# A change to a kernel

A Trainium2 kernel in Tile. Each change is traced through the code before it is run; then its result is given, and at the end why.

## The inputs

From the reference program:

~~~python
D_MODEL = 1024
BATCH = 1
SEQ = 512
DEPTH = 2
GRID_W = 64
CTX_LEN = 256
N_MIXERS = 2
N_FNET_LAYERS = (DEPTH + 1) // 2
N_RWKV_LAYERS = DEPTH // 2
N_VRES_LAYERS = N_RWKV_LAYERS - 1
FNET_GROUPS = 4
FNET_GROUP_DIM = D_MODEL // FNET_GROUPS
HEAD_SIZE = 64
N_HEADS = D_MODEL // HEAD_SIZE
D_DECAY_LORA = 64
D_AAA_LORA = 64
D_MV_LORA = 32
D_GATE_LORA = 128
N_DIRS = 2
N_EXPERTS = 16
D_EXPERT = 1024
CAPACITY_FACTOR = 2
NORM_EPS = 1e-6
LNX_EPS = 64e-5
CHUNK = 128
D_MIX = D_MODEL
GMLP_HEADS = 4
GMLP_HEAD_DIM = 64
GMLP_W = GMLP_HEADS * GMLP_HEAD_DIM
SSD_HEADS = 6
SSD_HEAD_DIM = 64
SSD_W = SSD_HEADS * SSD_HEAD_DIM
SSD_GROUPS = 2
SSD_STATE = 64
SSD_CONV = 4
SSD_XBC = SSD_W + 2 * SSD_GROUPS * SSD_STATE
MLA_HEADS = 6
MLA_NOPE = 64
MLA_ROPE = 32
MLA_V = 64
MLA_W = MLA_HEADS * MLA_V
MLA_Q_RANK = 384
MLA_KV_RANK = 256
ROPE_BASE = 10000.0
D_FF = 4 * D_MODEL
EPS = 1e-6
IN_WIDTHS = (2 * GMLP_W, SSD_W, SSD_XBC, SSD_HEADS, MLA_Q_RANK, MLA_KV_RANK, MLA_ROPE)
def setup_inputs(seed=0):
    out = dict(first_inputs(seed))
    for name, value in second_inputs(seed + 1).items():
        if name != "x":
            out[name + "_2"] = value
    return out
def setup_inputs(seed=0):
    import zlib
    import numpy as np
    out = dict(_drawn_inputs(seed))
    spreads = {}
    factors = {'ada_b': 3.055,
     'fnet_bo': 8.0,
     'rw_w1': 3.51,
     'rw_w2': 3.481,
     'rw_lnx_b': 8.0,
     'gmlp_v_norm_g_2': 8.0,
     'gmlp_b_s_2': 8.0,
     'ssd_conv_b_2': 2.832,
     'ssd_norm_g_2': 4.084,
     'mla_q_norm_g_2': 8.0,
     'mla_kv_norm_g_2': 8.0,
     'final_norm_g_2': 2.816}
    for name, (base, spread) in spreads.items():
        noise = np.random.default_rng([zlib.crc32(name.encode()), seed]).standard_normal(out[name].shape)
        drawn = base * np.exp(spread * noise) if base else spread * noise
        out[name] = __import__('jax').numpy.asarray(drawn.astype(out[name].dtype))
    for name, factor in factors.items():
        out[name] = (out[name] * factor).astype(out[name].dtype)
    return out
~~~

## The kernel

This version passes the check below. Parts that the changes do not touch are left out, as marked.

~~~python
import math
from contextlib import ExitStack, contextmanager
import numpy as np
import concourse.bass as bass
import concourse.tile as tile
from concourse import mybir
from concourse._compat import with_exitstack
F32 = mybir.dt.float32
F32R = mybir.dt.float32r
AF = mybir.ActivationFunctionType
ALU = mybir.AluOpType
AX = mybir.AxisListType
P = 128
D = 1024
KD = 8
T = 512
# ... lines 17 to 46 left out
    reset = np.broadcast_to((np.arange(768) % 64 != 0)[None], (P, 768))
    blk = (p[:, None] // 64 == p[None] // 64)
    heads = (p[:, None] // 64 == np.arange(64)[None])
    out["k_rw"] = np.concatenate([reset] + masks + [blk, heads], axis=1).astype(np.float32)
    half = 16
    inv_freq = np.power(np.float32(10000.0), -np.arange(half, dtype=np.float32) / np.float32(half)).astype(np.float32)
    ang = (np.arange(T, dtype=np.float32)[None, :] * inv_freq[:, None]).astype(np.float32)
    c, s = np.cos(ang), np.sin(ang)
    out["k_rope"] = np.concatenate([c, c, -s, s] * 2)
    e = np.arange(16)[:, None]
    out["k_sel"] = np.concatenate([p[None] // 64 - e, np.array([1, 3, 0, 2])[p[None] // 32] - e], axis=1).astype(np.float32)
    return {k: np.ascontiguousarray(v, dtype=np.float32) for k, v in out.items()}
_VECTORS = [
    [("c", 8), ("c_ctx", 8), ("norm_g", 32), ("fnet_bo", 8), ("final_g", 8)],
    [("ada_b", 96), ("norm_mix_g_2", 16), ("norm_mlp_g_2", 16)],
    [("final_norm_g_2", 8), ("ssd_norm_g_2", 6), ("gmlp_v_norm_g_2", 4), ("mla_q_norm_g_2", 6),
     ("mla_kv_norm_g_2", 4), ("ssd_conv_w_2", 40), ("ssd_conv_b_2", 10)],
    [("rw_mix", 48), ("rw_w0", 16), ("rw_a0", 16), ("rw_kk", 8), ("rw_ka", 8), ("rw_rk", 8), ("rw_lnx_b", 8)],
]
def _layouts(a):
    out = {"vectors": np.zeros((4, P, P), np.float32)}
    for g, names in enumerate(_VECTORS):
        rows = np.concatenate([np.asarray(a[n]).reshape(-1, P) for n, _ in names])
        out["vectors"][g, :len(rows)] = rows
    for name, t in (("x", T), ("ctx", TC)):
        out[name + "_rev"] = a[name][0][[t // 2] + list(range(t - 1, t // 2, -1))]
    rows = []
    for g in range(0, D, 256):
        rows += list(range(g, g + P + 1)) + list(range(g + 255, g + P, -1))
    out["fnet_wo_rows"] = a["fnet_wo"][0][rows]
    cols = list(range(2182, 2214)) + list(range(2198, 2214)) + list(range(2182, 2198)) + list(range(1536, 1542))
    out["w_in_rest"] = np.asarray(a["w_in_2"])[:, :, cols].reshape(2, KD, P, 70).transpose(0, 2, 1, 3)
    return {k: np.ascontiguousarray(v) for k, v in out.items()}
# ... lines 80 to 86 stand in the diff
    MIXB = dict(nb=2, a=3, mo=1, b=2)
    MIXS = dict(n=4, wr=3, ws=2, a=12, h=16, c=10, m=6, b=20, g=8)
    def __init__(self, ctx, tc, I):
        self.ctx, self.tc, self.nc, self.I = ctx, tc, tc.nc, I
        self.cp = ctx.enter_context(tc.tile_pool(name="cp", bufs=1))
        self.n = self.nsplit = 0
        self.stream = None
    def nm(self, s):
        self.n += 1
        return f"{s}_{self.n}"
    @contextmanager
    def psum(self, nb, **tags):
        with self.tc.tile_pool(name=self.nm("ps"), reuse_waits="tile", bufs=8, space=bass.MemoryType.PSUM) as ps:
            self.ps, self.NB = ps, dict(tags, ps=nb)
            yield
    @contextmanager
    def slab(self, n, wr=WR, ws=WS, **rings):
        with self.tc.tile_pool(name=self.nm("wp"), bufs=1, reuse_waits="tile") as wp, self.tc.tile_pool(name=self.nm("sl"), bufs=n, reuse_waits="tile") as sl:
            self.wp, self.sl, self.wr, self.ws, self.rings = wp, sl, wr, ws, dict(rings, u=n)
            yield
    def small(self, shape):
        return self.sl.tile(list(shape), F32, name=self.nm("s"), tag="s", bufs=12)
    def u(self, shape=(P, T), dt=F32, name="u", tag=None):
        tag = tag or self.stream
        tag = tag if tag in self.rings else "u"
        return self.sl.tile(list(shape), dt, name=self.nm(name), tag=tag, bufs=self.rings[tag])
    def ur(self, shape=(P, T), tag=None):
        return self.u(shape, F32R, "r", tag)
    def bank(self, tag=None, bufs=None):
        if bufs is None:
            tag = tag or self.stream
            tag = tag if tag in self.NB else "ps"
            bufs = self.NB[tag]
        return self.ps.tile([P, 512], F32, name=self.nm("b" + tag), tag=tag, bufs=bufs)
    def wraw(self, ap, k, n):
        t = self.wp.tile([P, k, n], F32, name=self.nm("wr"), tag="wr", bufs=self.wr)
        self.nc.sync.dma_start(t, ap)
        return t
    def wpair(self, shape):
        return [self.wp.tile(shape, F32R, name=self.nm(tag), tag=tag, bufs=self.ws) for tag in ("wh", "wl")]
# ... lines 127 to 141 left out
    def dense(self, W, n0, n1, moves, evac, K=D, between=None, w=DW):
        for _ in self.dense_blocks(W, n0, n1, moves, evac, K, w):
            if between is not None:
                between()
    def dense_blocks(self, W, n0, n1, moves, evac, K=D, w=DW):
# ... lines 147 to 149 left out
        for c0 in range(n0, n1, w):
            c1 = min(c0 + w, n1)
            js = list(range(0, c1 - c0, P))
            qs = [[self.bank("ps") for _ in moves] for _ in js]
            for k0 in range(0, kk, kn):
                k1 = min(k0 + kn, kk)
                hi, lo = self.wsplit(self.wraw(Wv[:, k0:k1, c0:c1], k1 - k0, c1 - c0))
                for jj, j0 in enumerate(js):
                    j1 = min(j0 + P, c1 - c0)
                    for i, (xs, t) in enumerate(moves):
                        self.mm3(qs[jj][i][:j1 - j0, :t], [(hi[:, k - k0, j0:j1], lo[:, k - k0, j0:j1], xs[k][0], xs[k][1]) for k in range(k0, k1)],
                                 start=k0 == 0, stop=k1 == kk)
            for jj, j0 in enumerate(js):
                m = min(P, c1 - c0 - j0)
                for i, (xs, t) in enumerate(moves):
                    evac(i, (c0 + j0 - n0) // P, qs[jj][i][:m, :t], m)
            yield
    def mm3(self, q, parts, start=True, stop=True):
        nc = self.nc
        n = len(parts)
        for k, (wh, wl, xh, xl) in enumerate(parts):
# ... lines 171 to 173 left out
    def setup(self):
        nc, I, cp = self.nc, self.I, self.cp
# ... lines 176 to 191 left out
        for g, names in enumerate(_VECTORS):
            rows = sum(r for _, r in names)
# ... lines 194 to 200 left out
        nc, I, cp = self.nc, self.I, self.cp
# ... lines 202 to 219 left out
    def ada_prep(self):
# ... lines 221 to 228 left out
        self.ada = [[None] * 6 for _ in range(2)]
    def ada_cols(self, layer, js, engines):
# ... lines 231 to 233 left out
        for j in js:
            qt = self.bank("ad")
            for h in range(2):
# ... lines 237 to 245 left out
                row = self.sl.tile([4, 512], F32, name=self.nm("ar"), tag="ar", bufs=1)
# ... lines 247 to 251 left out
            a4 = self.sl.tile([P, KD, 4], F32, name=self.nm("a4"), tag="a4", bufs=1)
            nc.vector.tensor_copy(a4, qt[:, :32].rearrange("p (k c) -> p k c", c=4))
            r = self.cp.tile([P, KD, 2], F32, name=self.nm("ada"))
# ... lines 255 to 262 left out
    def mod_vec(self, layer, which, s):
        nc = self.nc
        sc = self.ada[layer][3 * which + 1][:, :, s]
        sh = self.ada[layer][3 * which][:, :, s]
        g = self.V["norm_g"][:, (layer * 2 + which) * 8:(layer * 2 + which) * 8 + 8]
        A = self.cp.tile([P, KD], F32, name=self.nm("modA"))
        nc.vector.tensor_scalar_add(A, sc, 1.0)
        nc.vector.tensor_mul(A, A, g)
        B = self.cp.tile([P, KD], F32, name=self.nm("modB"))
# ... lines 272 to 279 left out
    def rsqrt(self, x, pool):
        nc = self.nc
        I32 = mybir.dt.int32
        y, w = [pool.tile(list(x.shape), F32, name=self.nm("nr"), tag="nr", bufs=4) for _ in range(2)]
# ... lines 284 to 311 left out
    def fold_in(self, src, rev, t):
        raw = []
        for a in range(t // 256):
            for s in (src, rev):
                raw.append([self.u() for _ in range(2)])
# ... lines 317 to 319 left out
    def fold(self, raw, t):
# ... lines 321 to 329 left out
        out = [[] for _ in range(n // 2)]
# ... lines 331 to 354 left out
    def dft_tokens(self, E, t, tb, odd):
# ... lines 356 to 358 left out
        for k in range(KD):
            h, ks = k // 4, slice(k % 4 * P, k % 4 * P + P)
            if t > 256:
                o = [self.u() for _ in range(2)]
# ... lines 363 to 380 left out
    def dft_h(self, G, g, A, B, t):
        nc = self.nc
        H = []
        for k in (2 * g, 2 * g + 1):
            ak = A[:, k:k + 1]
            g0 = self.small([P, 1])
            nc.vector.scalar_tensor_tensor(g0, G[k][0][:, 0:1], ak, B[:, k:k + 1], op0=ALU.mult, op1=ALU.add)
            H.append([])
            for v in range(2):
                hi, lo = self.pair([P, t])
                self.split(hi, lo, G[k][v], ak)
# ... lines 392 to 396 left out
    def dft_features(self, H, t, cs):
        nc = self.nc
        qs = [self.bank()[:, :t] for _ in range(2)]
        for v in range(2):
            self.mm3(qs[v], [(cs[0][:, k, v * P:v * P + P], cs[1][:, k, v * P:v * P + P], *H[k][v]) for k in range(2)])
        for i, (k, hl) in enumerate(((0, 0), (0, 1), (1, 0), (1, 1))):
            nc.tensor.matmul(qs[1][0:1], cs[0][:, k, P:P + 1], H[k][0][hl], start=i == 0, stop=i == 3, skip_group_check=True)
        e, d = self.u()[:, :t], self.u()[:, :t]
        nc.scalar.activation(e, qs[0], AF.Copy)
        nc.vector.tensor_sub(d, e, qs[1])
        nc.vector.tensor_add(e, e, qs[1])
# ... lines 408 to 412 left out
    def fnet_out(self, streams, F, between):
        nc = self.nc
        g1 = [self.ada[0][2][:, :, s] for s in range(2)]
        gb = [self.cp.tile([P, KD], F32, name=self.nm("gb")) for _ in range(2)]
# ... lines 417 to 424 left out
    def fnet(self, streams):
        I = self.I
# ... lines 427 to 435 left out
        E = self.fold(raw[0], T)
# ... lines 437 to 439 left out
        G = [self.dft_tokens(E, T, tbs[0], odd)]
        tbs.append([[self.table(v) for v in a] for a in tb[1]])
        cs = self.table(cs)
        E = self.fold(raw[1], TC)
        self.take(jobs, 2)
        G.append(self.dft_tokens(E, TC, tbs[1], odd))
# ... lines 446 to 450 left out
        mods = [self.mod_fold(s, t) for s, (_, t) in enumerate(streams)]
        H = self.dft_h(G[0], 0, *mods[0], T)
        for i, (s, g) in enumerate(steps):
            nxt = None
            if i < 7:
                s1, g1 = steps[i + 1]
                nxt = self.dft_h(G[s1], g1, *mods[s1], streams[s1][1])
# ... lines 458 to 464 left out
    def route(self, layer, s, x, t, out):
        nc, I = self.nc, self.I
# ... lines 467 to 517 left out
        slot, one = self.u([16, t]), self.u([16, t])
        nc.gpsimd.memset(one, 1.0)
        nc.vector.tensor_tensor_scan(slot, one, mask, 0.0, op0=ALU.mult, op1=ALU.add)
# ... lines 521 to 528 left out
        hx = [[[self.ur() for _ in range(2)] for _ in range(nt)] for _ in range(2)]
# ... lines 530 to 535 left out
        out[s] = dict(hx=hx, aff=aff, slot=slot, slotT=slotT, t=t, nt=nt, x=x)
# ... lines 537 to 542 left out
    def moe(self, layer, streams, st):
        nc, tc, I = self.nc, self.tc, self.I
# ... lines 545 to 605 left out
        def work(n):
            for _ in range(min(n, len(jobs))):
                jobs.pop(0)()
        def proj(W, e, hs, ls, after=None):
            qs = [self.bank() for _ in range(2)]
            Wv = W[e].rearrange("(k p) n -> p k n", p=P)
            for k in range(KD):
# ... lines 613 to 616 left out
                for i, (a, w) in enumerate(ops):
                    for h in range(2):
                        nc.tensor.matmul(qs[h][:a.shape[1]], a, w[:, 0, h * 512:(h + 1) * 512], start=k == 0 and i == 0,
# ... lines 620 to 623 left out
            return qs
# ... lines 625 to 664 left out
        def down(e):
# ... lines 666 to 668 left out
            if e % 2 == 0:
                YX[j] = [self.pair() for _ in range(2)]
            if two and e % 4 == 0:
                YC[g] = [self.pair() for _ in range(2)]
# ... lines 673 to 688 left out
            nc.tensor.matmul(q[:, :t], se, src["slot"], start=True, stop=True)
# ... lines 690 to 719 left out
    def rwkv_mix(self, x, c, sc):
        nc, V, I = self.nc, self.V, self.I
# ... lines 722 to 724 left out
        hs, xx = [u3("h") for _ in range(KD)], [u3("h") for _ in range(KD)]
# ... lines 726 to 774 left out
        def lora1(j, raw, parts, func):
            hi, lo = self.wsplit(raw)
            o0 = parts[0][0]
            qs = [self.bank() for _ in parts]
            for k in range(KD):
# ... lines 780 to 782 left out
                for (o, t), q in zip(parts, qs):
                    self.mm3(q[:, :t], [(hi[:, k], lo[:, k], xh[:, o - o0:o - o0 + t], xl[:, o - o0:o - o0 + t])], start=k == 0, stop=k == KD - 1)
            out = u3("hid", 0, F32R), u3("hid", 0, F32R)
            for (o, t), q in zip(parts, qs):
# ... lines 787 to 793 left out
            hi, lo = self.wsplit(self.wraw(W.rearrange("d j n -> (d j) n")[:, None, :], 1, D))
            for p in range(KD):
                for d in range(2):
                    r = slice(64 * d, 64 * d + 64)
                    st = u3("st")
                    for o, t in both:
                        q = self.bank()
                        self.mm3(q[:, :t], [(hi[r, 0, p * P:(p + 1) * P], lo[r, 0, p * P:(p + 1) * P], hid[0][r, o:o + t], hid[1][r, o:o + t])])
                        nc.scalar.activation(st[:, o:o + t], q[:, :t], AF.Sigmoid, bias=base[:, 8 * d + p:8 * d + p + 1])
                    nc.sync.dma_start(dst[d, p], st)
        def stage1(W):
            raw = self.wp.tile([P, KD, P], F32, name=self.nm("wr"), tag="wr", bufs=self.wr)
            for d in range(2):
                nc.sync.dma_start(raw[:, :, 64 * d:64 * d + 64], W[d].rearrange("(k p) n -> p k n", p=P))
            return raw
        def mixed_out(j, o, dst):
            for k in range(KD):
                nc.sync.dma_start(dst[k], mixed(j, k, o))
        def evg(i, n, q, rows):
            t = u3("st")[:, :T]
            nc.scalar.activation(t, q, AF.Copy)
            nc.sync.dma_start(sc["g"][n], t)
        hw = lora1(1, stage1(I["rw_w1"][0]), both, AF.Tanh)
        ha = lora1(4, stage1(I["rw_a1"][0]), both, None)
        lora2(I["rw_w2"][0], hw, V["rw_w0"], sc["sg"])
        mixed_out(0, TC, sc["xr"])
        mixed_out(2, 0, sc["xk"])
        mixed_out(3, 0, sc["xv"])
        raw = self.wraw(I["rw_g1"][0].rearrange("(k p) n -> p k n", p=P), KD, P)
        hg = lora1(5, raw, only, AF.Sigmoid)
        lora2(I["rw_a2"][0], ha, V["rw_a0"], sc["as"])
        self.dense(I["rw_g2"][0], 0, D, [([(hg[0][:, TC:], hg[1][:, TC:])], T)], evg, K=P)
    def rwkv_scan(self, sc):
# ... lines 827 to 833 stand in the diff
        with ExitStack() as es:
            rp = es.enter_context(tc.tile_pool(name="rk", bufs=1, side="right", reuse_waits="tile"))
            self.ps = es.enter_context(tc.tile_pool(name="rkps", bufs=1, space=bass.MemoryType.PSUM, reuse_waits="tile"))
            pool = [None, None]
            def tl(shape, tag, bufs, dt=F32):
                return rp.tile(shape, dt, name=self.nm(tag), tag=tag, bufs=bufs)
# ... lines 840 to 846 stand in the diff
            smask = cst[:, 768:1024].rearrange("p (d t) -> p d t", d=2)
            blk, blk2 = cst[:, 1024:1152], cst[:, 1152:1154]
            M = rp.tile([112, 32, 32], F32, name="lnM")
            Xl = rp.tile([112, 32, 32], F32, name="lnX")
            nc.gpsimd.memset(M, 0.0)
# ... lines 852 to 858 stand in the diff
            def acol(d, c):
                o = 64 * c if c < 4 else 256 + 128 * (c - 4) + 64 * d
                return slice(o, o + 64)
            def half(d):
                return slice(64 * d, 64 * d + 64)
            def order(d):
                return (0, 2, 1) if d else (0, 1, 2)
            def xview(tile_, d):
                return tile_[:, 256:].rearrange("p (c a t) -> p c a t", c=8, a=2)[:, :, d]
            lmask = rp.tile([P, 64], F32, name="lmask")
            for d in range(2):
                nc.vector.tensor_copy(lmask[half(d)], smask[half(d), d, 64 * d:64 * d + 64])
            def inputs(name, t):
                X = []
                for k in range(KD):
                    raw = tp([P, t], "xl", 3)
                    nc.sync.dma_start(raw, sc[name][k])
                    X.append((tp([P, t], "x", 16, F32R), tp([P, t], "x", 16, F32R)))
                    self.split(X[k][0], X[k][1], raw, pool=k % 2 == 1)
                return X
            def weights(W, k0, kn, c0, n):
                raw = tp([P, kn, n], "wr", 4)
                nc.sync.dma_start(raw, W.rearrange("(k p) n -> p k n", p=P)[:, k0:k0 + kn, c0:c0 + n])
                hi, lo = tp([P, kn, n], "wh", 3, F32R), tp([P, kn, n], "wl", 3, F32R)
                self.split(hi, lo, raw)
# ... lines 884 to 890 stand in the diff
                            self.mm3(q[:, :t], [(hi[:, k], lo[:, k], X[k0 + k][0][:, o:o + t], X[k0 + k][1][:, o:o + t]) for k in range(4)],
                                     start=k0 == 0, stop=k0 == 4)
                    evac(n, qs)
                    yield
            def evr(n, qs):
                t = tp([P, T], "ev", 3)
                nc.scalar.activation(t, qs[0], AF.Copy)
                nc.sync.dma_start(sc["r"][n], t)
            both = ((0, TC), (TC, T))
            kks = []
            def evk(n, qs):
                kt, sq = tp([P, TA], "ek", 7), tp([P, TA], "ek", 7)
                for (o, t), q in zip(both, qs):
                    nc.scalar.activation(kt[:, o:o + t], q[:, :t], AF.Copy)
                nc.sync.dma_start(sc["k"][n], kt)
# ... lines 906 to 912 stand in the diff
                if n in (0, 2, 4, 7):
                    for n, kt, kk in kks:
                        nc.scalar.activation(kk, kk, AF.Exp, scale=-0.5)
                        nc.vector.scalar_tensor_tensor(kk, kt, V["rw_kk"][:, n:n + 1], kk, op0=ALU.mult, op1=ALU.mult)
                        nc.sync.dma_start(sc["kk"][n], kk)
# ... lines 918 to 924 stand in the diff
                            q = qs[a // 2][:, a % 2 * 256:a % 2 * 256 + 256]
                            ts = slice(a * P, a * P + P)
                            for k in range(2):
                                xh, xl = X[k0 + k]
                                nc.tensor.matmul(q, xh[:, ts], hi[:, k], start=k0 + k == 0 and a % 2 == 0, stop=False, skip_group_check=True)
                                nc.tensor.matmul(q, xh[:, ts], lo[:, k], start=False, stop=False, skip_group_check=True)
                                nc.tensor.matmul(q, xl[:, ts], hi[:, k], start=False, stop=k0 + k == KD - 1, skip_group_check=True)
                    for i, q in enumerate(qs):
                        t = tp([P, 2, 256], "ev", 3)
                        nc.scalar.activation(t, q.rearrange("p (a n) -> p a n", a=2), AF.Copy)
# ... lines 935 to 941 stand in the diff
                    nc.sync.dma_start(sg[d], sc["sg"][d, p])
                    nc.sync.dma_start(a_[d], sc["as"][d, p])
                    if d == 0:
                        nc.sync.dma_start(kk, sc["kk"][p])
                        nc.sync.dma_start(kT, sc["k"][p])
                rT, ks = tl([P, T], "t2", 3), tl([P, T], "t2", 3)
                nc.sync.dma_start(rT, sc["r"][p])
                ka = V["rw_ka"][:, p:p + 1]
                ka1 = rp.tile([P, 1], F32, name=self.nm("ka1"), tag="ka1", bufs=2)
                nc.vector.tensor_scalar(ka1, ka, -1.0, 1.0, op0=ALU.mult, op1=ALU.add)
                AR, BK = {}, {}
                for d in range(2):
                    cum, exc = tl([P, TA], "t3", T3), tl([P, TA], "t3", T3)
                    nc.vector.tensor_tensor_scan(cum, reset, sg[d], 0.0, op0=ALU.mult, op1=ALU.add)
                    nc.gpsimd.memset(exc[:, 0:1], 0.0)
                    nc.vector.tensor_tensor_scan(exc[:, 1:], sg[d][:, :TA - 1], reset[:, 1:], 0.0, op0=ALU.add, op1=ALU.mult)
                    (sa_, fa), (sr_, fr), (sb_, fb) = (((exc, -KAP), (cum, -KAP), (cum, KAP)), ((cum, KAP), (exc, KAP), (exc, -KAP)))[d]
                    BK[d] = tl([P, NC, 2, 64], "BK", 2)
                    nc.scalar.activation(BK[d][:, :, d], sb_.rearrange(c64, t=64), AF.Exp, scale=fb)
                    AR[d] = tl([P, 1280], "AR", 2)
                    nc.scalar.activation(AR[d][:, 0:TC], sa_[:, 0:TC], AF.Exp, scale=fa)
                    nc.scalar.activation(xview(AR[d], d), sa_[:, TC:].rearrange(c64, t=64), AF.Exp, scale=fa)
                    nc.scalar.activation(xview(AR[d], 1 - d), sr_[:, TC:].rearrange(c64, t=64), AF.Exp, scale=fr)
                    PC[p][d] = rp.tile([P, NC], F32, name=self.nm("pc"), tag="pc", bufs=16)
                    nc.scalar.activation(PC[p][d], cum.rearrange(c64, t=64)[:, :, 63], AF.Exp, scale=-KAP)
                    kd = cum
                    nc.scalar.activation(kd, a_[d], AF.Identity, bias=ka1, scale=ka)
                    nc.gpsimd.tensor_mul(kd, kd, kT)
                    nc.vector.tensor_mul(a_[d], a_[d], kk)
                    nc.vector.tensor_mul(BK[d][:, :, 1 - d], BK[d][:, :, d], kd.rearrange(c64, t=64))
                    nc.vector.tensor_mul(BK[d][:, :, d], BK[d][:, :, d], a_[d].rearrange(c64, t=64))
                    nc.sync.dma_start(sc["bk"][p, d], BK[d].rearrange("p c a t -> p (c a t)"))
                    A0, A1, R1 = AR[d][:, 0:TC], xview(AR[d], d), xview(AR[d], 1 - d)
                    nc.vector.scalar_tensor_tensor(A0, A0, -1.0, kk[:, 0:TC], op0=ALU.mult, op1=ALU.mult)
                    nc.vector.scalar_tensor_tensor(A1, A1, -1.0, kk[:, TC:].rearrange(c64, t=64), op0=ALU.mult, op1=ALU.mult)
                    nc.gpsimd.tensor_mul(R1, R1, rT.rearrange(c64, t=64))
                    nc.sync.dma_start(sc["ar"][p, d], AR[d])
                    if d == 0:
                        nc.gpsimd.tensor_copy(ks, kd[:, TC:])
                    else:
                        nc.gpsimd.tensor_add(ks, ks, kd[:, TC:])
# ... lines 983 to 989 stand in the diff
                                                 start=True, stop=True, skip_group_check=True)
                        nc.vector.tensor_mul(L[h][:, c0:c0 + n], q[:, :64 * n].rearrange(c64, t=64), lmask[:, None, :].to_broadcast([P, n, 64]))
                    for d in range(2):
# ... lines 993 to 1004 stand in the diff
                nc.scalar.activation(M[64:112], Xl[64:112].rearrange("l s t -> l t s"), AF.Copy)
                nc.gpsimd.memset(Xl, 0.0)
                nc.gpsimd.memset(bass.AP(tensor=Xl.tensor, offset=Xl.offset, ap=[list(Xl.ap[0]), [33, 32]]), 1.0)
                for s in range(31):
                    n, w = 31 - s, s + 1
                    tmp = tl([112, 256], "tmp", 2)
                    tv = tmp[:, :n * w].rearrange("l (i j) -> l i j", j=w)
                    nc.vector.tensor_mul(tv, M[:, s, s + 1:, None].to_broadcast([112, n, w]), Xl[:, s, None, :w].to_broadcast([112, n, w]))
                    nc.vector.tensor_add(Xl[:, s + 1:, :w], Xl[:, s + 1:, :w], tv)
                nc.scalar.activation(M, Xl.rearrange("l s t -> l t s"), AF.Copy)
# ... lines 1015 to 1020 stand in the diff
                        for b in range(2):
                            nc.sync.dma_start(X[64 * d + 32 * b:64 * d + 32 * b + 32, :, h, 32 * b:32 * b + 32], lanes_ap(gl[2 - d], d, h, b, 0, NC))
                    for h in range(2):
                        nc.sync.dma_start(XN[96 * d:96 * d + 32, :, h], lanes_ap(gl[1 + d], d, h, d, 0, NC))
                R0 = [slice(96 * d, 96 * d + 32) for d in range(2)]
# ... lines 1026 to 1032 stand in the diff
                            for d in range(2):
# ... lines 1034 to 1040 stand in the diff
                            for d in range(2):
                                nc.tensor.matmul(qv[R0[d], c, h], XN[R1_[d], c0 + c, h], X[R1_[d], c0 + c, h, O1[d]], start=True, stop=True, skip_group_check=True)
                    for d in range(2):
                        nc.scalar.activation(X[R0[d], c0:c0 + n, :, O1[d]], qv[R0[d]], AF.Copy)
                nc.sync.dma_start(sc["xi"][p], X.rearrange("p c h t -> p (c h t)"))
            def fetch(S, i):
                p = S["p"]
                xi = S["X", i] = tp([P, 4, 2, 64], "XI", NXI)
                for d in range(2):
                    g = order(d)[i]
                    bk = S["BK", d, i] = tp([P, 4, P], "bk", NBK)
                    nc.sync.dma_start(bk, sc["bk"][p, d][:, 512 * g:512 * g + 512].rearrange("p (c t) -> p c t", c=4))
                    ar = S["AR", d, i] = tp([P, 512], "ar", NAR)
                    o, w = (512 * g - 256, 512) if g else (0, 256)
                    nc.sync.dma_start(ar[:, :w], sc["ar"][p, d][:, o:o + w])
                    nc.sync.dma_start(xi[half(d)], sc["xi"][p][half(d), 512 * g:512 * g + 512].rearrange("p (c h t) -> p c h t", c=4, h=2))
                    t = S["Z", d, i] = tp([P, 4, P], "Z", NZ)
                    nc.gpsimd.memset(t[half(d)], 0.0)
                    nc.sync.dma_start(t[half(1 - d)], sc["v"][256 * g:256 * g + 256, P * p:P * p + P].rearrange("(c t) v -> t c v", t=64))
            def late(S, i):
                w = 128 if i else 64
                for d in range(2):
                    bk, ar = S["BK", d, i], S["AR", d, i]
                    m = smask[:, d] if i else smask[:, d, 64 * d:64 * d + 64]
                    for h in range(2):
                        q = bank("sc", NS)
                        for c in range(4):
                            nc.tensor.matmul(q[:, w * c:w * c + w], bk[half(h), c], ar[half(h), w * c:w * c + w], start=True, stop=True)
                        t = S["SC", d, h, i] = tp([P, 512], "SC", NSC)
                        nc.vector.tensor_mul(t[:, :4 * w].rearrange("p (c t) -> p c t", c=4), q[:, :4 * w].rearrange("p (c t) -> p c t", c=4),
                                             m[:, None, :].to_broadcast([P, 4, w]))
                    q = bank("sc", NS)
                    for c in range(4):
                        nc.tensor.transpose(q[:, 128 * c:128 * c + 128], bk[:, c], self.ident)
                    t = S["BT", d, i] = tp([P, 4, P], "BT", NBT)
                    nc.scalar.activation(t, q.rearrange("p (c t) -> p c t", c=4), AF.Copy)
            DH = [(d, h) for h in range(2) for d in range(2)]
            def one(S, step):
                p, i = S["p"], step // 4
                St = S["St"]
                cd = (step, 3 - step if step < 4 else 15 - step)
# ... lines 1082 to 1086 left out
                if step == 4:
                    S["Y"] = [tp([P, 4, P], "y", 4) for _ in range(2)]
                qs = [bank("ch", CH) for _ in range(2)]
                if step:
                    for d in range(2):
                        r = slice(0, P) if i else half(d)
                        o = w * (cd[d] % 4)
                        nc.tensor.matmul(qs[d][r, :P], S["AR", d, i][:, o:o + w], St[d], start=True, stop=False, skip_group_check=True)
                for d, h in DH:
                    nc.tensor.matmul(qs[d][half(d), half(h)], SC(d, h, 0), Z[d][:, half(h)],
                                     start=step == 0 and h == 0, stop=True, skip_group_check=True)
                rh = [tp([P, P], "rh", 8) for _ in range(2)]
                for d in range(2):
                    nc.scalar.activation(rh[d][half(d)], qs[d][half(d), :P], AF.Copy)
                qx = [bank("ch", CH) for _ in range(2)]
# ... lines 1102 to 1105 left out
                if step < NC - 1:
                    nx = (step + 1, 3 - step - 1 if step + 1 < 4 else 15 - step - 1)
                    for d in range(2):
# ... lines 1109 to 1111 left out
                        q = bank("ch", CH)
# ... lines 1113 to 1122 left out
                if i:
                    for d, h in DH:
                        nc.tensor.matmul(qs[d][half(1 - d), half(h)], SC(d, h, 1), Z[d][:, half(h)], start=False, stop=True, skip_group_check=True)
                    for d in range(2):
                        c = cd[d]
                        nc.scalar.activation(S["Y"][d][half(c % 2), (c - 4) // 2], qs[d][half(1 - d), :P], AF.Copy)
            def finish(S):
                p = S["p"]
                y, y1 = S["Y"]
                vt, w, g = tp([P, 4, P], "f", 2), tp([P, P], "lw", 1), tp([P, T], "f", 2)
                nc.sync.dma_start(vt, sc["v"][TC:, P * p:P * p + P].rearrange("(a t) v -> t a v", t=P))
                lw = I["rw_lnx_w"]
                nc.sync.dma_start(w, bass.AP(tensor=lw.tensor, offset=lw.offset + P * p, ap=[[0, P], [1, P]]))
                nc.sync.dma_start(g, sc["g"][p])
                st = rp.tile([P, 2, 8], F32, name=self.nm("st"), tag="st", bufs=2)
                def v8(t):
                    return t.rearrange("p a (h v) -> p (a h) v", h=2)
                def b8(t):
                    return t[:, :, None].to_broadcast([P, 8, 64])
                nc.vector.tensor_add(y, y, y1)
                nc.vector.tensor_reduce(st[:, 0], v8(y), axis=AX.X, op=ALU.add)
                nc.vector.tensor_scalar_mul(st[:, 0], st[:, 0], 1.0 / 64)
                nc.vector.tensor_sub(v8(y), v8(y), b8(st[:, 0]))
                nc.scalar.activation(y1, y, AF.Square)
                nc.vector.tensor_reduce(st[:, 1], v8(y1), axis=AX.X, op=ALU.add)
                nc.vector.tensor_scalar(st[:, 1], st[:, 1], 1.0 / 64, 64e-5, op0=ALU.mult, op1=ALU.add)
                self.rsqrt(st[:, 1], rp)
                nc.vector.tensor_mul(v8(y), v8(y), b8(st[:, 1]))
                nc.gpsimd.tensor_mul(y, y, w[:, None].to_broadcast([P, 4, P]))
                nc.gpsimd.tensor_mul(v8(vt), v8(vt), b8(bonus[p]))
                nc.gpsimd.tensor_add(y, y, vt)
                q = bank("sc", NS)
                for a in range(4):
                    nc.tensor.transpose(q[:, a * P:(a + 1) * P], y[:, a], self.ident)
                nc.vector.scalar_tensor_tensor(g, q, V["rw_lnx_b"][:, p:p + 1], g, op0=ALU.add, op1=ALU.mult)
                nc.sync.dma_start(sc["o"][p], g)
            with tc.tile_pool(name="rk2", bufs=1, reuse_waits="tile") as p2, \
                    tc.tile_pool(name="rkp2", bufs=1, space=bass.MemoryType.PSUM, reuse_waits="tile") as ps2:
                pool[:] = p2, ps2
                for _ in product(I["rw_wr"][0], inputs("xr", T), ((0, T),), evr):
# ... lines 1163 to 1172 stand in the diff
                SB = [[[p3.tile([P, P], F32, name=f"sb{j}{d}{i}") for i in range(3)] for d in range(2)] for j in range(2)]
                for t in SB[0][0] + SB[0][1] + SB[1][0] + SB[1][1]:
                    nc.gpsimd.memset(t, 0.0)
                S = [dict(p=p, St=[None, None]) for p in range(KD)]
                G = self.STAGGER
                lates = sorted((G * p + 4 * i, p, i) for p in range(KD) for i in range(3))
                nf = nl = 0
                for tick in range(-4, G * (KD - 1) + NC + 1):
                    while nf < len(lates) and lates[nf][0] <= tick + self.FETCH:
                        fetch(S[lates[nf][1]], lates[nf][2])
                        nf += 1
                    while nl < len(lates) and lates[nl][0] <= tick + self.LATE:
                        with tc.high_priority(offset=LP):
                            late(S[lates[nl][1]], lates[nl][2])
                        nl += 1
                    for p in range(KD):
# ... lines 1189 to 1196 stand in the diff
    def rwkv_out(self, x, sc):
        nc = self.nc
        g1 = self.ada[1][2][:, :, 0]
        H = []
        for k in range(KD):
            o = self.u()
            nc.sync.dma_start(o, sc["o"][k])
            H.append(self.pair())
            self.split(H[k][0], H[k][1], o)
        def ev(i, n, q, rows):
            nc.vector.scalar_tensor_tensor(x[:, n], q, g1[:, n:n + 1], x[:, n], op0=ALU.mult, op1=ALU.add)
        self.dense(self.I["rw_wo"][0], 0, D, [(H, T)], ev)
    def rwkv_scratch(self, pool):
        def dr(name, shape):
            return pool.tile(shape, F32, name=name)
        return {"k": dr("s_k", [8, P, 768]), "kk": dr("s_kk", [8, P, 768]), "x": dr("s_x", [P, KD * T]),
                "xr": dr("s_xr", [8, P, 512]), "xk": dr("s_xk", [8, P, 768]), "xv": dr("s_xv", [8, P, 768]),
# ... lines 1214 to 1220 stand in the diff
            self.nc.tensor.matmul(q, self.ones, a, start=i == 0, stop=i == len(parts) - 1)
        return q
    def prep2(self):
        nc, I, cp = self.nc, self.I, self.cp
        def bc(name, n, ap):
            tl = cp.tile([P, n], F32, name=name)
            nc.sync.dma_start(tl, ap)
            return tl
        def rep(a, off, parts, dims):
            return bass.AP(tensor=a.tensor, offset=a.offset + off, ap=[[0, parts]] + dims)
        self.dtb = bc("dtb", 12, rep(I["ssd_dt_bias_2"], 0, P, [[1, 12]]))
        self.alog = bc("alog", 12, rep(I["ssd_a_log_2"], 0, P, [[1, 12]]))
        self.negA = cp.tile([P, 12], F32, name="negA")
        nc.scalar.activation(self.negA, self.alog, AF.Exp)
        nc.vector.tensor_scalar_mul(self.negA, self.negA, -1.0)
        self.dsk = cp.tile([P, 2, 3], F32, name="dsk")
        for l in range(2):
            for h in range(2):
                nc.sync.dma_start(self.dsk[64 * h:64 * h + 64, l], rep(I["ssd_d_2"], 6 * l + h, 64, [[2, 3]]))
    def layer2_masks(self, pool):
        m = pool.tile([P, 3, P], F32, name="masks")
        self.nc.sync.dma_start(m, self.I["k_le"].rearrange("p (a b) -> p a b", a=3))
        self.le, self.mbs, self.mbq = m[:, 0], m[:, 1], m[:, 2]
    def layer2(self, l, x):
        nc, I, V = self.nc, self.I, self.V
        self.stream = "a"
        Win = I["w_in_2"][l]
        mix = [None] * 8
        raw = self.wraw(I["w_in_rest"][l], KD, 70)
        trig = self.u(tag="u")
        nc.sync.dma_start(trig, I["k_rope"])
        H, r = self.xsplit(x, V["norm_mix_g_2"][:, 8 * l:8 * l + 8], "h")
# ... lines 1253 to 1297 left out
    def mla(self, l, mv, r, Win, krope, trig, mix):
        nc, I, V = self.nc, self.I, self.V
# ... lines 1300 to 1318 left out
        Ck, rk = out["kv"]
# ... lines 1320 to 1324 left out
        sc = 1.0 / math.sqrt(96.0)
        qo = None
        def project(h):
# ... lines 1328 to 1339 left out
            qT, qs = self.u(), self.u()
            nc.vector.tensor_mul(qT[0:64], q[0:64], rq[0:64])
            nc.vector.tensor_mul(qT[64:96], q[64:96], rqr[64:96])
            nc.vector.tensor_mul(qs[64:96], q[96:128], rqr[96:128])
            nc.vector.tensor_add(qT[64:96], qT[64:96], qs[64:96])
# ... lines 1345 to 1356 left out
        def softmax(qT, kT):
            ps = [None] * 4
            for bs in ((0, 2), (1,), (3,)):
                q = self.bank()
                o = 0
                for b in bs:
# ... lines 1363 to 1367 left out
                    mx = self.sl.tile([P, 2], F32, name=self.nm("mxs"), tag="mxs", bufs=8)
                    nc.vector.tensor_reduce(mx[:, 0:1], s, axis=AX.X, op=ALU.max)
                    nc.vector.tensor_scalar_mul(mx[:, 0:1], mx[:, 0:1], -sc)
                    p = ps[b] = self.u()
# ... lines 1372 to 1374 left out
            return ps
        def attend(h, ps, vt, qo):
            o0 = 64 * (h % 2)
            for js in ((0,), (1, 3), (2,)):
                q = self.bank()
                o = 0
                for j in js:
                    for b in range(j, 4):
                        nc.tensor.transpose(q[:, o + (b - j) * P:o + (b - j + 1) * P], ps[b][:, j * P:(j + 1) * P], self.ident)
# ... lines 1384 to 1395 left out
        for h in range(6):
# ... lines 1397 to 1403 left out
            ps = softmax(qT, kT)
            yield
            attend(h, ps, vt, qo)
            yield
    def ssd(self, l, mv, r, Win, sm, mix):
        nc, I, V = self.nc, self.I, self.V
        cp = self.sl
        def sm46(name):
            return cp.tile([P, 4, 6], F32, name=name, tag=name, bufs=1)
# ... lines 1413 to 1440 left out
        cdec = cp.tile([P, 4, 3], F32, name="sscdec", tag="sscdec", bufs=1)
# ... lines 1442 to 1457 left out
        yield from self.dense_blocks(Win, 896, 1536, mv, ev, w=self.MW)
# ... lines 1459 to 1465 left out
        yield from self.dense_blocks(Win, 512, 896, mv, evz, w=self.MW)
# ... lines 1467 to 1485 left out
        for c in range(3):
# ... lines 1487 to 1492 left out
            hn = cp.tile([P, 3, 64], F32, name=self.nm("sshp"), tag="sshp", bufs=3)
# ... lines 1494 to 1549 left out
        nc, I, V = self.nc, self.I, self.V
# ... lines 1551 to 1555 left out
        yield from self.dense_blocks(Win, 0, 512, mv, ev, w=self.MW)
# ... lines 1557 to 1613 left out
def tile_model(ctx, tc, I, out):
    K = _K(ctx, tc, I)
    dp = ctx.enter_context(tc.tile_pool(name="dr", bufs=1, space=bass.MemoryType.DRAM))
    sc = K.rwkv_scratch(dp)
    flat = "p k t -> p (k t)"
    with tc.tile_pool(name="xc", bufs=1, side="right", reuse_waits="tile") as xp:
# ... lines 1620 to 1634 left out
    with tc.tile_pool(name="xc2", bufs=1, reuse_waits="tile") as xp:
# ... lines 1636 to 1676 left out
~~~

## The check

Each version is built for the chip and then run in the instruction-level simulator with its race detector on. The run must end, and the outputs must be finite and agree with the reference within bounds. A version can fail by a data race, a semaphore race, a deadlock, NaN or inf, wrong values, a read of memory that it has not written, or a refusal by the build. The simulator fills memory that was never written with NaN and refuses most reads of bytes that still belong to an earlier tile. Tile gives a tile its slot at its first write; tiles of one tag take their slots in the order in which the code first writes them, while other ready work may be reordered; a deadlock over slots is found when the kernel is built.

## Change 1, to the kernel above

~~~diff
--- before.py
+++ after.py
@@ -80,7 +80,7 @@
 class _K:
     WR, WS = 7, 4
     PSPLIT, JOBS = 3, 1
-    RWKV = 2, 6, 8, 6, 6, 12, 6, 4, 3, 4
+    RWKV = 1, 7, 2, 5, 8, 6, 6, 12, 6, 4, 3, 4
     STAGGER, FETCH, LATE = 6, 4, 2
     MIXR = dict(n=2, wr=2, ws=2, h=16, x=12, m=6, st=4, hid=6, sq=8)
     ORDER = "020100100210210011010210210001021020101001001010101001"
@@ -827,7 +827,7 @@
         nc, tc, V, I = self.nc, self.tc, self.V, self.I
         TA = TC + T
         KAP = math.exp(-0.5)
-        NS, CH, T3, NZ, NBT, NSC, NAR, NBK, NXI, NLT = self.RWKV
+        NEA, NPJ, NS, CH, T3, NZ, NBT, NSC, NAR, NBK, NXI, NLT = self.RWKV
         HP, LP = 100000, 50000
         NC = 12
         c64 = "p (c t) -> p c t"
@@ -840,7 +840,7 @@
             def tp(shape, tag, bufs, dt=F32):
                 return pool[0].tile(shape, dt, name=self.nm(tag), tag=tag, bufs=bufs)
             def bank(tag, bufs):
-                return (self.ps if tag == "sc" else pool[1]).tile([P, 512], F32, name=self.nm("b" + tag), tag=tag, bufs=bufs)
+                return (self.ps if tag == "ea" else pool[1]).tile([P, 512], F32, name=self.nm("b" + tag), tag=tag, bufs=bufs)
             cst = rp.tile([P, 1154], F32, name="rkc")
             nc.sync.dma_start(cst, I["k_rw"][:, :1154])
             reset = cst[:, 0:768]
@@ -852,7 +852,6 @@
             nc.gpsimd.memset(Xl, 0.0)
             X = rp.tile([P, NC, 2, 64], F32, name="lnXT")
             nc.gpsimd.memset(X, 0.0)
-            gl = sc["gl"]
             def lanes_ap(buf, d, h, b, c0, c1):
                 base = (64 * d + 24 * h + b + 2 * c0) * 1024
                 return bass.AP(tensor=buf.tensor, offset=buf.offset + base, ap=[[32, 32], [2048, c1 - c0], [1, 32]])
@@ -884,7 +883,7 @@
                 return hi, lo
             def product(W, X, parts, evac):
                 for n in range(KD):
-                    qs = [bank("pj", 6) for _ in parts]
+                    qs = [bank("pj", NPJ) for _ in parts]
                     for k0 in (0, 4):
                         hi, lo = weights(W, k0, 4, P * n, P)
                         for (o, t), q in zip(parts, qs):
@@ -906,7 +905,7 @@
                 kkv = V["rw_kk"][:, n:n + 1]
                 nc.scalar.activation(sq, kt, AF.Square, scale=kkv)
                 for o, t in both:
-                    q = bank("pj", 6)
+                    q = bank("pj", NPJ)
                     nc.tensor.matmul(q[:, :t], blk, sq[:, o:o + t], start=True, stop=True)
                     nc.scalar.activation(sq[:, o:o + t], q[:, :t], AF.Ln, bias=self.eps12)
                 kks.append((n, kt, sq))
@@ -918,7 +917,7 @@
                     kks.clear()
             def values(W, X):
                 for c0 in range(0, D, 256):
-                    qs = [bank("pj", 6) for _ in range(3)]
+                    qs = [bank("pj", NPJ) for _ in range(3)]
                     for k0 in range(0, KD, 2):
                         hi, lo = weights(W, k0, 2, c0, 256)
                         for a in range(6):
@@ -935,7 +934,9 @@
                         nc.sync.dma_start(sc["v"][256 * i:256 * i + 256, c0:c0 + 256].rearrange("(a t) n -> t a n", t=P), t)
                     yield
             bonus, PC = [None] * KD, [[None, None] for _ in range(KD)]
-            def early(p):
+            Ls = [None] * KD
+            def early_a(p):
+                gl = sc["gl"][p % 2]
                 kT, kk = tl([P, TA], "t3", T3), tl([P, TA], "t3", T3)
                 sg, a_ = [[tl([P, TA], "t3", T3) for _ in range(2)] for _ in range(2)]
                 for d in range(2):
@@ -983,7 +984,7 @@
                 L = [tl([P, NC, 64], "LT", NLT) for _ in range(2)]
                 for h in range(2):
                     for c0, n in ((0, 8), (8, 4)):
-                        q = bank("sc", NS)
+                        q = bank("ea", NEA)
                         for c in range(n):
                             for d in range(2):
                                 nc.tensor.matmul(q[half(d), 64 * c:64 * c + 64], BK[d][half(h), c0 + c, d], AR[d][half(h), acol(d, c0 + c)],
@@ -993,12 +994,15 @@
                         for b in range(2):
                             r = slice(64 * d + 32 * b, 64 * d + 32 * b + 32)
                             nc.sync.dma_start(lanes_ap(gl[0], d, h, b, 0, NC), L[h][r, :, 32 * b:32 * b + 32])
+                Ls[p] = L
                 nc.vector.scalar_tensor_tensor(ks, rT, V["rw_rk"][:, p:p + 1], ks, op0=ALU.mult, op1=ALU.mult)
-                q = bank("sc", NS)
+                q = bank("ea", NEA)
                 for a in range(4):
                     nc.tensor.matmul(q[:, 2 * a:2 * a + 2], ks[:, a * P:(a + 1) * P], blk2, start=True, stop=True)
                 bonus[p] = rp.tile([P, 8], F32, name=self.nm("bo"), tag="bo", bufs=8)
                 nc.vector.tensor_copy(bonus[p], q[:, :8])
+            def early_b(p):
+                gl = sc["gl"][p % 2]
                 flat = "l s t -> l (s t)"
                 nc.sync.dma_start(M[0:48].rearrange(flat), gl[0][0:48])
                 nc.sync.dma_start(Xl[64:112].rearrange(flat), gl[0][64:112])
@@ -1015,6 +1019,8 @@
                 for buf, src in ((gl[1], Xl), (gl[2], M)):
                     nc.sync.dma_start(buf[0:48], src[0:48].rearrange(flat))
                     nc.sync.dma_start(buf[64:112], src[64:112].rearrange(flat))
+            def early_c(p):
+                gl, L = sc["gl"][p % 2], Ls[p]
                 XN = tl([P, NC, 2, 32], "XN", 1)
                 for d in range(2):
                     for h in range(2):
@@ -1026,7 +1032,7 @@
                 R1_ = [slice(32 + 32 * d, 64 + 32 * d) for d in range(2)]
                 O1 = [slice(32 - 32 * d, 64 - 32 * d) for d in range(2)]
                 for c0, n in ((0, 8), (8, 4)):
-                    q = bank("sc", NS)
+                    q = bank("ea", NEA)
                     qv = q[:, :64 * n].rearrange("p (c h j) -> p c h j", c=n, h=2)
                     for c in range(n):
                         for h in range(2):
@@ -1034,7 +1040,7 @@
                                 nc.tensor.matmul(qv[R1_[d], c, h], L[h][R0[d], c0 + c, O1[d]], XN[R0[d], c0 + c, h], start=True, stop=True, skip_group_check=True)
                     nc.scalar.activation(XN[32:64, c0:c0 + n], qv[32:64], AF.Copy)
                     nc.scalar.activation(XN[64:96, c0:c0 + n], qv[64:96], AF.Copy)
-                    q = bank("sc", NS)
+                    q = bank("ea", NEA)
                     qv = q[:, :64 * n].rearrange("p (c h j) -> p c h j", c=n, h=2)
                     for c in range(n):
                         for h in range(2):
@@ -1163,10 +1169,18 @@
                     pass
                 for n, _ in enumerate(product(I["rw_wk"][0], inputs("xk", TA), both, evk)):
                     if n in (0, 4):
-                        early(n // 4)
+                        early_a(n // 4)
+                    if n == 5:
+                        early_b(0)
                 for n, _ in enumerate(values(I["rw_wv"][0], inputs("xv", TA))):
-                    if n in (0, 2):
-                        early(2 + n // 2)
+                    if n == 0:
+                        early_a(2)
+                        early_c(0)
+                        early_b(1)
+                    if n == 2:
+                        early_a(3)
+                        early_c(1)
+                        early_b(2)
             with tc.tile_pool(name="rk3", bufs=1, reuse_waits="tile") as p3, \
                     tc.tile_pool(name="rkp3", bufs=1, space=bass.MemoryType.PSUM, reuse_waits="tile") as ps3:
                 pool[:] = p3, ps3
@@ -1189,8 +1203,11 @@
                         if 0 <= tick - G * p < NC:
                             with tc.high_priority(offset=HP):
                                 one(S[p], tick - G * p)
-                    if tick >= 0 and tick % G == 0 and 4 + tick // G < KD:
-                        early(4 + tick // G)
+                    if tick >= 0 and tick % G == 0:
+                        q = 4 + tick // G
+                        for f, q in ((early_a, q), (early_c, q - 2), (early_b, q - 1)):
+                            if q < KD:
+                                f(q)
                     for p in range(KD):
                         if tick == G * p + NC:
                             finish(S[p])
@@ -1214,7 +1231,7 @@
                 "r": dr("s_r", [8, P, 512]), "v": dr("s_v", [768, D]), "g": dr("s_g", [8, P, 512]),
                 "bk": dr("s_bk", [8, 2, P, 1536]), "ar": dr("s_ar", [8, 2, P, 1280]), "xi": dr("s_xi", [8, P, 1536]),
                 "sg": dr("s_sg", [2, 8, P, 768]), "as": dr("s_as", [2, 8, P, 768]), "o": dr("s_o", [8, P, 512]),
-                "gl": [dr(f"s_gl{i}", [P, 1024]) for i in range(3)]}
+                "gl": [[dr(f"s_gl{j}{i}", [P, 1024]) for i in range(3)] for j in range(2)]}
     def colsum(self, parts):
         q = self.bank()
         for i, a in enumerate(parts):
~~~

### Trace

1. The diff, in order.
- `RWKV` goes from ten entries to twelve: `1, 7, 2, 5, 8, 6, 6, 12, 6, 4, 3, 4`.
- The unpack gains `NEA, NPJ` in front.
- `bank` takes tag "ea" from `self.ps` (pool rkps) and every other tag from `pool[1]`.
- The line `gl = sc["gl"]` is removed from the outer scope.
- The "pj" banks in `product`, `evk` and `values` go from 6 to `NPJ`.
- `early` becomes `early_a` (scans, AR/BK, L, bonus), `early_b` (the solve on M and Xl) and `early_c` (X, XN, the cross-block matmuls). `Ls` carries the L pair from a to c, and `gl` is chosen by `p % 2`.
- "sc" banks in the early code become "ea".
- The call sites reorder the stages. `sc["gl"]` becomes 2 × 3 DRAM tiles.

2. Unpack by position: NEA=1, NPJ=7, NS=2, CH=5, T3=8, NZ=6, NBT=6, NSC=12, NAR=6, NBK=4, NXI=3, NLT=4. That is twelve names for twelve values. Against the old tuple only CH changed, 6 to 5. NLT is still 4.

3. Do the PSUM banks fit? Each `[P, 512]` F32 tile is 2 KiB, one bank. With rkp2 open the count is ea 1 + pj 7 = 8. With rkp3 open it is ea 1 + sc 2 + ch 5 = 8. The Trainium skill's PSUM page gives 8 banks per partition. "sc" is asked for only in `late` and `finish`, which are called in the rkp3 phase, where `pool[1]` is ps3. The space is exact.

4. Does `values` fit in 7 pj banks? It takes three per column block and `product` takes one per part, so neither holds more than before. In `one`, `qs` and `qx` take four "ch" banks and a later `q = bank("ch", CH)` takes one more for each d, with 5 available. Some of those lines (1102 to 1122) are left out, so whether another ch bank is live there cannot be read. No finding rests on it.

5. Names: `early_a`, `early_b` and `early_c` each set `gl = sc["gl"][p % 2]`, and `lanes_ap` takes its buffer as an argument. The printed uses of gl all fall inside these functions. `Ls[p] = L` is stored before `early_c(p)` is called: a(0) precedes c(0), a(2) precedes c(2). In the tick loop at tick 0 the calls are a(4), c(2), b(3); c(2) needs b(2), which ran at values n == 2. At the last useful tick, tick 30 with G=6, q=9: a is skipped, c(7) runs and b(8) is skipped; b(7) ran at tick 24. The last loop tick is G*7+12=54, so tick 30 is reached. Every p gets a, b and c once, in that order.

6. DRAM reuse: a(2) writes `gl[0]` of parity 0 after b(0) has read it. c(0) reads `gl[1]` and `gl[2]` of parity 0, while b(2), which writes them again, is called after c(0). The tiles come from a Tile pool, so the write-after-read dependencies are tracked. M and Xl are single tiles with b(0), b(1), b(2) in sequence, also tracked. X is rewritten only in `early_c`, by each call after the previous call's `sc["xi"]` has been sent; tracked as well.

7. Lifetimes of L. The allocation is `L = [tl([P, NC, 64], "LT", NLT) for _ in range(2)]`, two tiles of a four-slot ring. The first write is `nc.vector.tensor_mul(L[h][:, c0:c0 + n], q..., ...)`. The last reader has moved to `early_c`: `nc.tensor.matmul(qv[R1_[d], c, h], L[h][R0[d], c0 + c, O1[d]], ...)`. How many pairs are live at once?
- `wk` n == 0: a(0) takes slots 0 and 1.
- `wk` n == 4: a(1) takes slots 2 and 3.
- n == 5: b(0) reads no L.
- `values` n == 0: a(2) comes first and needs two more, then c(0), then b(1).
When a(2) writes its first L, L(0) still has a reader ahead in c(0), and L(1) has one in c(1). All four slots are held.

8. Could c(0) simply be scheduled ahead, since other ready work may be reordered? c(0) needs `q = bank("ea", NEA)` with NEA=1. In a(2), code order gives an "ea" bank before that one: h=0, (c0, n) = (0, 8). Tiles of one tag are first written in code order, so that bank's matmuls in a(2) go first. They read BK and AR of p=2. Those tiles are rings of 2 (one pair per p), whose printed readers are all in a(p) itself, so they become free and these matmuls can run.

9. Follow the cycle from there.
- a(2)'s ea bank is released only after its reader, the `tensor_mul` into `L(2)[0]`.
- That `tensor_mul` is the first write of the LT tile and needs a slot of L(0).
- L(0)'s slot is released only after all its accessors, which include the matmuls of c(0).
- The matmuls of c(0) need the single ea bank, which a(2) holds, and behind it a(2) still has three L banks and the bonus bank to write first.
Nothing in this circle can move. If a(2)'s first matmul is held back instead, c(0)'s bank still may not be written before a(2)'s. So priorities do not break it.

10. Was the passing order free of this? The old `early(p)` wrote L, read it in its own XN matmuls and ended. With 4 slots, two p could overlap, and the release of L(p) depended on no code behind the write of L(p+2). The same four slots now span three calls of a before the first c, six tiles in all. The tick loop repeats it: tick 0 calls a(4) before c(2), with L(2) and L(3) both still to be read in c(2) and c(3).

11. Other new places, briefly. The ea ring of one bank inside `early_c` alternates two q tiles per chunk; each is read by its `activation` before the next is written, so it closes alone. Bonus is copied out of its bank before c begins. The gl buffers add only DRAM. The tags "t3" and "t2" keep all printed uses inside `early_a`, so the split does not lengthen them.

12. Weighing: bank counts, names and DRAM parity close. The LT ring does not: a(2) waits for slots whose last reader, c(0), stands behind it and also behind it on the one-bank "ea" ring. This holds on every schedule and needs no timing. The forecast is a slot deadlock, found when the kernel is built, ahead of any numeric result.

Verdict before the run: it deadlocks (chance of passing: 4 in 100).

### Result

The version deadlocked.

~~~text
DeadlockException: Deadlock detected!
Tile BK_3255_13250 (needed by I-13251, InstActivation from kernel.py::961) is waiting for a slot of tag 'BK' of pool 'rk' (bufs=2); all of that tag's slots are held by BK_3156_12526, BK_3161_12550.
Tile AR_3256_13252 (needed by I-13255, InstActivation from kernel.py::965) is waiting for a slot of tag 'AR' of pool 'rk' (bufs=2); all of that tag's slots are held by AR_3157_12528, AR_3162_12552.
Tile bea_3167_12589 (needed by I-12590, InstMatmult from kernel.py::990) is waiting for a slot of tag 'ea' of pool 'rkps' (bufs=1); all of that tag's slots are held by bea_3166_12571.
Tile LT_3164_12569 (needed by I-12588, InstTensorTensor from kernel.py::992) is waiting for a slot of tag 'LT' of pool 'rk' (bufs=4); all of that tag's slots are held by LT_2953_11421, LT_2954_11422, LT_3028_11868, LT_3029_11869.
Tile t3_3259_13270 (needed by I-13272, InstMemset from kernel.py::957) is waiting for a slot of tag 't3' of pool 'rk' (bufs=8); all of that tag's slots are held by t3_3244_13228, t3_3245_13229, t3_3247_13231, t3_3248_13232, t3_3249_13233, t3_3253_13245, t3_3254_13246, t3_3258_13269.
Tile ka1_3545_14716 (needed by I-14717, InstTensorScalarPtr from kernel.py::952) is waiting for a slot of tag 'ka1' of pool 'rk' (bufs=2); all of that tag's slots are held by ka1_3252_13243, ka1_3367_13923.
Tile XN_3271_13367 (needed by I-13372, InstDMACopy from kernel.py::1030) is waiting for a slot of tag 'XN' of pool 'rk' (bufs=1); all of that tag's slots are held by XN_3172_12643.
Tile Z_3468_14439 (needed by I-14440, InstMemset from kernel.py::1064) is waiting for a slot of tag 'Z' of pool 'rk3' (bufs=6); all of that tag's slots are held by Z_3328_13810, Z_3331_13818, Z_3347_13869, Z_3350_13877, Z_3433_14312, Z_3436_14320.
[cut]
~~~

## Trying a fix

Steps 7 to 9 found it: LT_3164 waits at I-12588 behind four held LT slots, and bea_3166 keeps bea_3167 out. The message is cut. Calling `early_c(p - 2)` before `early_a(p)` at all three places frees a pair without the SBUF of two more slots.

~~~diff
--- before.py
+++ after.py
@@ -1175,10 +1175,10 @@
                 for n, _ in enumerate(values(I["rw_wv"][0], inputs("xv", TA))):
                     if n == 0:
+                        early_c(0)
                         early_a(2)
-                        early_c(0)
                         early_b(1)
                     if n == 2:
+                        early_c(1)
                         early_a(3)
-                        early_c(1)
                         early_b(2)
             with tc.tile_pool(name="rk3", bufs=1, reuse_waits="tile") as p3, \
@@ -1206,5 +1206,5 @@
                     if tick >= 0 and tick % G == 0:
                         q = 4 + tick // G
-                        for f, q in ((early_a, q), (early_c, q - 2), (early_b, q - 1)):
+                        for f, q in ((early_c, q - 2), (early_a, q), (early_b, q - 1)):
                             if q < KD:
                                 f(q)
~~~

With c first, at most two L pairs are live, so four LT slots suffice, and the ea banks of c(p-2) precede those of a(p). Each c still follows its b: b(0) and b(1) come earlier, and c(2) at tick 0 follows b(2). No buffer grows. The remaining risk is the ch ring of five, whose use in left-out lines cannot be counted, but evacuation of `qx` likely frees slots. Chance of passing: 86 in 100.

The patched version passed the check.

The run confirms that the reordered calls build and pass the check; the patched version was not run on a chip. The patch cures the fault and keeps the three stages. It gives up letting the `ea` banks of a(p) run ahead of those of c(p-2). The swaps at a(3) and in the tick loop mend the same slip, but no run tested them alone. That `qx` frees `ch` slots remains a guess at left-out lines.

## Why change 1 failed

The deciding rule is Tile's: tiles of one tag are first written in code order, and a slot is freed only after the last use of the tile that holds it. Before the change, the cross-block matmuls that read L stood in the same `early(p)` as the writes, so no call for a later p came between a pair and its last reader.

On a chip. The build stops while the instructions are being ordered, so no program exists and nothing reaches a chip.

The trace in hindsight. The forecast was right, and steps 7 to 9 decided it. Step 4 could not settle the "ch" banks from the printed lines; the patched version builds and passes with five. Step 6's DRAM ordering was not tested by the failing build, which stopped earlier; the patched version passed with the race detector on and the same parity buffers. Step 10's second place, a(4) before c(2) at tick 0, is reordered in the patched version too, where the tick list puts c(q-2) ahead of a(q).

To carry over. When a function is split into stages called in a new order, count for each ring the tiles written before the call that holds their last reader, and where they outnumber its slots, check whether that reader in turn waits on the waiting writer, for example for a slot of another ring that the writer's call takes first.
